# A change to a kernel

A Trainium2 kernel in raw Bass. Each change is traced through the code before it is run; then its result is given, and at the end why.

## The inputs

From the reference program:

~~~python
D_MODEL = 1024
BATCH = 1
SEQ = 256
DEPTH = 2
N_A_LAYERS = DEPTH // 2
N_B_LAYERS = DEPTH - N_A_LAYERS
A_HEADS = 16
A_HEAD_DIM = D_MODEL // A_HEADS
MOBA_BLOCK = 256
MOBA_TOPK = 3
MOBA_QCHUNK = 64
B_HEADS = 8
B_HEAD_DIM = D_MODEL // (2 * B_HEADS)
B_QBLOCK = 128
D_FF = 128 * (-(-8 * D_MODEL // (3 * 128)))
CONV_WIDTH = 3
ROPE_THETA = 500000.0
ROPE_FRACTION = 4
LN_EPS = 1e-5
SUBLN_EPS = 1e-5
DEEPNORM_ALPHA = (2 * DEPTH) ** 0.25
DEEPNORM_BETA = (8 * DEPTH) ** -0.25
kernel_name = "yoco_moba_diffattn_convffn_deepnorm"
_drawn_inputs = setup_inputs
def setup_inputs(seed: int = 0) -> dict:
    key = jax.random.key(seed)
    ks = jax.random.split(key, 16)
    D = D_MODEL
    f32 = jnp.float32
    nrm = lambda k, shape, s: jax.random.normal(k, shape, f32) * s
    x = jax.random.normal(ks[0], (BATCH, SEQ, D), f32)
    offsets = jax.random.randint(ks[1], (BATCH, 1), 0, 1024, dtype=jnp.int32)
    positions = offsets + jnp.arange(SEQ, dtype=jnp.int32)[None, :]
    qkv_scale = jnp.concatenate([jnp.ones((2 * D,), f32), jnp.full((D,), DEEPNORM_BETA, f32)])
    a_w_qkv = nrm(ks[2], (N_A_LAYERS, D, 3 * D), D ** -0.5) * qkv_scale
    a_w_o = nrm(ks[3], (N_A_LAYERS, D, D), D ** -0.5 * DEEPNORM_BETA)
    kv_scale = jnp.concatenate([jnp.ones((D,), f32), jnp.full((D,), DEEPNORM_BETA, f32)])
    w_kv_shared = nrm(ks[4], (D, 2 * D), D ** -0.5) * kv_scale
    b_w_q = nrm(ks[5], (N_B_LAYERS, D, D), D ** -0.5)
    b_w_o = nrm(ks[6], (N_B_LAYERS, D, D), D ** -0.5 * DEEPNORM_BETA)
    b_lambda = nrm(ks[7], (N_B_LAYERS, 4, B_HEAD_DIM), 0.1)
    b_subln_g = 1.0 + nrm(ks[8], (N_B_LAYERS, 2 * B_HEAD_DIM), 0.02)
    ln_g = 1.0 + nrm(ks[9], (DEPTH, 2, D), 0.02)
    ln_b = nrm(ks[10], (DEPTH, 2, D), 0.02)
    ffn_w_in = nrm(ks[11], (DEPTH, D, 2 * D_FF), D ** -0.5)
    ffn_conv_w = nrm(ks[12], (DEPTH, CONV_WIDTH, D_FF), CONV_WIDTH ** -0.5)
    ffn_conv_b = nrm(ks[13], (DEPTH, D_FF), 0.01)
    ffn_w_out = nrm(ks[14], (DEPTH, D_FF, D), D_FF ** -0.5 * DEEPNORM_BETA)
    return {"x": x, "positions": positions, "a_w_qkv": a_w_qkv, "a_w_o": a_w_o,
            "w_kv_shared": w_kv_shared, "b_w_q": b_w_q, "b_w_o": b_w_o,
            "b_lambda": b_lambda, "b_subln_g": b_subln_g, "ln_g": ln_g, "ln_b": ln_b,
            "ffn_w_in": ffn_w_in, "ffn_conv_w": ffn_conv_w, "ffn_conv_b": ffn_conv_b,
            "ffn_w_out": ffn_w_out}
def setup_inputs(seed=0):
    import zlib
    import numpy as np
    out = dict(_drawn_inputs(seed))
    spreads = {}
    factors = {'b_subln_g': 23.923, 'ffn_conv_b': 8.0}
    for name, (base, spread) in spreads.items():
        noise = np.random.default_rng([zlib.crc32(name.encode()), seed]).standard_normal(out[name].shape)
        drawn = base * np.exp(spread * noise) if base else spread * noise
        out[name] = __import__('jax').numpy.asarray(drawn.astype(out[name].dtype))
    for name, factor in factors.items():
        out[name] = (out[name] * factor).astype(out[name].dtype)
    return out
~~~

## The kernel

This version passes the check below. Parts that the changes do not touch are left out, as marked.

~~~python
import math
from contextlib import ExitStack
import concourse.bass as bass
import numpy as np
from concourse import mybir
F32 = mybir.dt.float32
F32R = mybir.dt.float32r
I32 = mybir.dt.int32
ALU = mybir.AluOpType
ACT = mybir.ActivationFunctionType
AX = mybir.AxisListType
P = 128
RAW_RING = 3
RING = 4
CHUNK = 2048
FIRST = 3
PIECES = 4
WARM_UP = (6, 2, 2)
X_ORDER = (0, 2, 1, 3)
BATCH, MOVED = 4, 14
HIDDEN = 4
MOVE_AHEAD = 6
COLUMNS = ((0, 0), (1, 0), (0, 1), (1, 1), (2, 0), (2, 1))
MASKED = -1e30
SUM_EPS = 1e-5
ROPE_THETA = 500000.0
TWO_PI = 2.0 * math.pi
ROUND = 1.5 * 2.0 ** 23
def two_pi_pieces():
    rest, pieces = TWO_PI, []
    for _ in range(3):
        e = math.floor(math.log2(rest)) - 11
        piece = math.floor(rest / 2.0 ** e) * 2.0 ** e
        pieces.append(piece)
        rest -= piece
    return pieces
STEPS = {
# ... lines 38 to 63 left out
PV_GROUPS = ((0, 1, 2, 3), (4, 5, 6, 7), (8, 9, 10, 11), (12, 13), (14, 15))
PAIR_GROUP = [n for n, heads in enumerate(PV_GROUPS) for _ in heads[::2]]
LAG = {"move": 3.0, "prob_move": 3.0}
TURN_FILLS = ("probT", "outT")
LANDING, FIRST_LANDING = (6.2, 5.6), {3: 9.5, 4: 12.5, 5: 15.5}
HOP = (0.57, 0.11)
PATIENCE = (
# ... lines 71 to 75 left out
TAKES = (
# ... lines 77 to 82 left out
def column(mat, g):
    return COLUMNS.index((mat, g))
def rank(cg):
    return sum(mat < 2 for mat, _ in COLUMNS[:cg])
def mixer_schedule(layer, first_chunk):
    A = layer == 0
    after = {}
    def add(step, *needs):
        after[step] = [n for n in needs if n in after]
    chunk = lambda cg, kt: first_chunk + 2 * cg + kt // 4
    ahead = [] if A else [("proj", 1, kt, 0) for kt in range(4)]
    if A:
        products = [("proj", 0, kt, st) for kt in range(8) for st in range(2)]
    else:
        products = [("proj", 0, kt, 0) for kt in range(8)] + ahead + [("proj", 0, kt, 1) for kt in range(8)]
    products += [("proj", 1, kt, st) for kt in range(4) for st in range(2) if ("proj", 1, kt, st) not in ahead]
    products += [("proj", 1, kt, st) for kt in range(4, 8) for st in range(2)]
    products += [("proj", cg, 4 * h + k, st) for cg in range(2, 6) for h in range(2) for st in range(2) for k in range(4)]
    products += [("wo", kt, st, half) for st in range(2) for half in range(2) for kt in range(4)]
    products += [("wo", kt, 0, half) for two in ((4, 5), (6, 7)) for half in range(2) for kt in two]
    products += [("wo", kt, 1, half) for kt in range(4, 6) for half in range(2)]
    products += [("wo", kt, 1, half) for half in range(2) for kt in range(6, 8)]
# ... lines 105 to 125 left out
    for cg, (mat, g) in enumerate(COLUMNS):
        for st in range(2):
# ... lines 128 to 178 left out
    for kt in range(8):
        for st in range(2):
# ... lines 181 to 235 left out
        engine, takes = STEPS[step[0]]
# ... lines 237 to 250 left out
        elif step[0] in ("qkT_out", "probT_out") or not A and step[0] == "out_lo":
            turn_bank_free = end[step]
    return order
def yoco_trunk(nc, x, positions, a_w_qkv, a_w_o, w_kv_shared, b_w_q, b_w_o, b_lambda, b_subln_g,
               ln_g, ln_b, ffn_w_in, ffn_conv_w, ffn_conv_b, ffn_w_out, out):
    SEQ, D = x.shape[1], x.shape[2]
    LAYERS = ln_g.shape[0]
    DFF = ffn_w_out.shape[1]
    ST, KT = SEQ // P, D // P
    FT = DFF // P
    GROUPS = FT // 2
    HALF = D // 2
    ALPHA = (2 * LAYERS) ** 0.25
    SCALE = 64 ** -0.5
    LAMBDA_INIT = 0.8 - 0.6 * math.exp(-0.3 * (LAYERS // 2))
    ROT = 8
    assert (SEQ, D, LAYERS, FT % 2) == (256, 1024, 2, 0)
    QKV_CHUNKS, WO_CHUNKS = 12, 4
    LAYER_CHUNKS = QKV_CHUNKS + WO_CHUNKS + 3 * GROUPS
    CHUNKS = LAYERS * LAYER_CHUNKS
    MAPS = 16
    POOL_SPLITS = {}
    for layer in range(LAYERS):
# ... lines 274 to 278 left out
    POOL_PARTS = [part for n in range(2 * LAYERS) for st in range(ST) for parts in POOL_SPLITS.get((n, st), ([], [])) for part in parts]
    POOL_CHUNKS = sorted({c for c, _ in POOL_PARTS})
    SHARED = LAYER_CHUNKS + 1
    BY_HALVES = [QKV_CHUNKS + WO_CHUNKS + 1, LAYER_CHUNKS, SHARED, LAYER_CHUNKS + QKV_CHUNKS + WO_CHUNKS + 1]
    def pool_count(c, half):
        return POOL_PARTS.index((c, half)) + 1
    def by_vector(c):
        return (c, 1) not in POOL_PARTS
# ... lines 287 to 290 left out
    def second_behind(i):
        if i == GROUPS - 1:
            return [GROUPS - 4, GROUPS - 3]
        return [i - 3] if i >= 3 else []
# ... lines 295 to 298 left out
    def ffn_chunk(layer, i, which):
        return layer * LAYER_CHUNKS + QKV_CHUNKS + WO_CHUNKS + ffn_order.index((i, which))
    IN_CHUNKS = {ffn_chunk(layer, i, h) for layer in range(LAYERS) for i in range(GROUPS) for h in range(2)}
    def raw_count(c):
        return sum(32 if n in IN_CHUNKS else 16 for n in range(c % RAW_RING, c + 1, RAW_RING))
    ffn_moves_ahead = {}
    for layer in range(LAYERS):
# ... lines 306 to 308 left out
    for layer in range(LAYERS):
# ... lines 310 to 317 left out
    def turned_column(layer, n):
        return [c for c in COLUMNS if c[0] < 2][n % 4], layer + n // 4
    def x_position(n, f):
        return X_ORDER.index(f) if n == 0 else f
    def pairs_of(n):
        return slice(PV_GROUPS[n][0] // 2, PV_GROUPS[n][-1] // 2 + 1)
    def pair_cols(n):
        pairs = len(PV_GROUPS[n]) // 2
        return group_bank(n)[:, 0:pairs * SEQ].rearrange("p (k q) -> p k q", k=pairs)
    def group_bank(n):
        return turn_bank if n == len(PV_GROUPS) - 1 else out_bank
    def proj_bank(cg, st):
        return wide[2 + st] if cg == 1 else wide[st]
    with ExitStack() as ctx:
        def sb(name, shape, dt=F32):
            return ctx.enter_context(nc.sbuf_tensor(name, shape, dt))
        def sem(name):
            return ctx.enter_context(nc.semaphore(name))
        raw = [sb(f"raw{s}", [P, CHUNK]) for s in range(RAW_RING)]
# ... lines 337 to 345 left out
        v_rows = sb("v_rows", [P, ST, D])
        oT_hi = sb("oT_hi", [P, KT, SEQ], F32R)
        oT_lo = sb("oT_lo", [P, KT, SEQ], F32R)
        zeros = oT_hi[:, 0:2, :].rearrange('p a q -> p (a q)')
        hT_hi = [oT_hi[:, 2 * b:2 * b + 2, :] for b in range(HIDDEN)]
        hT_lo = [oT_lo[:, 2 * b:2 * b + 2, :] for b in range(HIDDEN)]
        masked = sb("masked", [P, 2, 3 * P])
        probs = sb("probs", [P, 4, 3 * P])
        probsT = sb("probsT", [P, 4, 3 * P])
        probsT_A = [probsT[:, :, :].rearrange("p s k -> p (s k)"), spare[:, :]]
        neg_max = sb("neg_max", [P, 4, ST])
        sums = sb("sums", [P, 4, ST])
        recips = sb("recips", [P, 4, ST])
        head_rows = spare[:, 0:2 * SEQ].rearrange("p (a q) -> p a q", a=2)
        head_out = spare[:, 2 * SEQ:3 * SEQ].rearrange("p (s d) -> p s d", s=ST)
        squares = spare[:, 3 * SEQ:4 * SEQ].rearrange("p (s d) -> p s d", s=ST)
        mean_sq = sb("mean_sq", [P, 2, ST])
        rms_inv = sb("rms_inv", [P, 2, ST])
        conv = headT[0][:, 0:2, :]
# ... lines 365 to 406 left out
        def bank(name):
            return ctx.enter_context(nc.psum_tensor(name, [P, 512], F32))
# ... lines 409 to 412 left out
        side = [score_bank[0], score_bank[1], turn_bank, out_bank]
# ... lines 414 to 416 left out
        hi_done, lo_done, chunk_used = sem("hi_done"), sem("lo_done"), sem("chunk_used")
        x_in = [sem(f"x_in{f}") for f in range(2 * ST)]
        pos_in, small_in, norm_in, out_stored = sem("pos_in"), sem("small_in"), sem("norm_in"), sem("out_stored")
        consts_done = sem("consts_done")
        angle_done, sines_done, lam_dot_done, lam_exp_done = (
            sem("angle_done"), sem("sines_done"), sem("lam_dot_done"), sem("lam_exp_done"))
        pool_step, dve_step = sem("pool_step"), sem("dve_step")
        xT_filled, xhi_done, xlo_done = sem("xT_filled"), sem("xhi_done"), sem("xlo_done")
        x_pair_filled = sem("x_pair_filled")
        x_pair_hi_done, x_pair_lo_done = sem("x_pair_hi_done"), sem("x_pair_lo_done")
        cols_filled, cols_drained = sem("cols_filled"), sem("cols_drained")
        first_half_done, proj_drained, rope_done = sem("first_half_done"), sem("proj_drained"), sem("rope_done")
        turn_filled, turn_drained, turned_done = sem("turn_filled"), sem("turn_drained"), sem("turned_done")
        prob_turned, prob_moved = sem("prob_turned"), [sem(f"prob_moved{n}") for n in range(2)]
        moved = {(mat, g): sem(f"moved_{'qk'[mat]}{g}") for mat in range(2) for g in range(2)}
        scores_done, max_done, exp_done, norm_done = (
            sem("scores_done"), sem("max_done"), sem("exp_done"), sem("norm_done"))
        pv_done, squares_done, eps_done, mean_sq_done, rms_done, head_done = (
            sem("pv_done"), sem("squares_done"), sem("eps_done"), sem("mean_sq_done"), sem("rms_done"), sem("head_done"))
# ... lines 436 to 441 left out
        piece_in = [sem(f"piece_in{q}") for q in range(PIECES - 1)]
        hi_pieces, lo_pieces, pool_lo_done = sem("hi_pieces"), sem("lo_pieces"), sem("pool_lo_done")
# ... lines 444 to 446 left out
        def carried(part):
            return in_moved.rearrange("p a (j s t) -> p j s a t", j=4, s=ST)[:, part]
        def by_quarters(tile):
            return tile.rearrange("p (s a t) -> p s a t", s=ST, a=4)
        block = ctx.enter_context(nc.Block())
        @block.sync
        def _(sp):
            def load_x(f):
                st, half = divmod(f, 2)
                cols = slice(half * HALF, (half + 1) * HALF)
                sp.dma_start(xs[:, st, cols], x[0, st * P:(st + 1) * P, cols]).then_inc(x_in[f], 16)
            def load_small():
                sp.dma_start(lam_in[:, :, :], bass.AP(tensor=b_lambda.tensor, offset=b_lambda.offset,
                                                          ap=[[0, P], [64, 4], [1, 64]])
                               ).then_inc(small_in, 16)
                sp.dma_start(sub_g[:, :], b_subln_g[0].rearrange("(p o) -> p o", o=1)).then_inc(small_in, 16)
                for layer in range(LAYERS):
                    sp.dma_start(conv_rows[0:3 * FT, layer, :],
                                   ffn_conv_w[layer].rearrange("t (j p) -> (t j) p", p=P)).then_inc(small_in, 16)
                    sp.dma_start(conv_rows[3 * FT:4 * FT, layer, :],
                                   ffn_conv_b[layer].rearrange("(j p) -> j p", p=P)).then_inc(small_in, 16)
            load_x(0)
            def move(layer, cg):
                mat, g = COLUMNS[cg]
                sp.wait_ge(turned_done, 4 * layer + rank(cg) + 1)
                for a in range(4):
                    into = headT[1][:, 4 * g + a, :] if mat else headT[0][:, 4 * g:4 * g + 4, 64 * a:64 * a + 64]
                    sp.dma_start(into,
                                 turned[32 * a:32 * a + 32, rank(cg) % 2, :, :]).then_inc(moved[mat, g], 16)
            def prob_move(n):
                maps = min(BATCH, MOVED - BATCH * n)
                sp.wait_ge(prob_turned, BATCH * n + maps)
                if n == 1:
                    sp.wait_ge(prob_moved[0], 64)
                elif n >= 2:
                    sp.wait_ge(pv_done, BATCH * (n - 1))
                for a in range(4):
                    part = slice(a * maps * 3 * 32, (a + 1) * maps * 3 * 32)
                    sp.dma_start(probsT_A[n % 2][:, part],
                                 prob_stage[n][32 * a:32 * a + 32].rearrange("p b s k q -> p b (s k q)")
                                 ).then_inc(prob_moved[n % 2], 16)
            def in_move(layer, i):
                t = GROUPS * layer + i
                sp.wait_ge(in_turned, ST * t + ST)
                for a in range(4):
                    sp.dma_start(in_moved[:, a, :], turned[32 * a:32 * a + 32, t % 2, :, :]).then_inc(in_carried, 16)
            def load(c, *parts):
                if c in ffn_moves_ahead:
# ... lines 495 to 497 left out
                        move(layer, n)
                    else:
                        prob_move(n)
                if c >= RAW_RING and not by_vector(c - RAW_RING):
                    sp.wait_ge(pool_lo_done, pool_count(c - RAW_RING, 1))
                    if c - RAW_RING == SHARED:
                        sp.wait_ge(shared_lo_done, 1)
                elif c >= RAW_RING:
                    sp.wait_ge(lo_done, c - RAW_RING + 1)
                slot = c % RAW_RING
                for into, src in parts:
                    sp.dma_start(into(raw[slot][:, :]), src).then_inc(raw_in[slot], 16)
            for layer in range(LAYERS):
                base = layer * LAYER_CHUNKS
                for cg, (mat, g) in enumerate(COLUMNS):
                    if layer == 0:
                        w, col = a_w_qkv[0], mat * D + g * HALF
                    else:
                        w, col = (b_w_q[0], g * HALF) if mat == 0 else (w_kv_shared, (mat - 1) * D + g * HALF)
                    for h in range(2):
                        c = base + 2 * cg + h
                        src = w[4 * P * h:4 * P * (h + 1), col:col + HALF].rearrange("(k p) n -> p k n", p=P)
                        if c == 0:
                            for q in range(PIECES):
                                sp.dma_start(raw[c][:, q * HALF:(q + 1) * HALF],
                                             src[:, q, :]).then_inc(piece_in[q] if q < PIECES - 1 else raw_in[c], 16)
                                if q == 0:
                                    load_x(X_ORDER[1])
                            load_x(X_ORDER[2])
                            load_x(X_ORDER[3])
                        elif c < FIRST:
                            sp.dma_start(raw[c][:, 0:CHUNK // 2].rearrange("p (k n) -> p k n", k=2),
                                         src[:, 0:2, :]).then_inc(first_in[c], 16)
                            sp.dma_start(raw[c][:, CHUNK // 2:CHUNK].rearrange("p (k n) -> p k n", k=2),
                                         src[:, 2:4, :]).then_inc(raw_in[c], 16)
                        else:
# ... lines 534 to 543 left out
                def load_in(i):
                    for h in range(2):
                        load(ffn_chunk(layer, i, h),
                             *[(lambda r, w=w: r.rearrange("p (k w n) -> p k w n", k=4, w=2)[:, :, w, :],
                                w_in[:, 4 * h:4 * h + 4, w * DFF + i * 2 * P:w * DFF + (i + 1) * 2 * P]) for w in range(2)])
                def load_out(i):
                    load(ffn_chunk(layer, i, 2), (lambda r: r.rearrange("p (k n) -> p k n", k=2), w_out[:, 2 * i:2 * i + 2, :]))
# ... lines 551 to 559 left out
            for st in range(ST):
                for half in range(2):
                    cols = slice(half * HALF, (half + 1) * HALF)
                    sp.wait_ge(norm_x_done, 4 * (2 * LAYERS - 1) + 2 * st + half + 1)
                    sp.dma_start(out[0, st * P:(st + 1) * P, cols], xs[:, st, cols]).then_inc(out_stored, 16)
            sp.wait_ge(out_stored, 16 * 2 * ST)
        @block.gpsimd
        def _(pool):
# ... lines 568 to 575 left out
            def pool_link(ins):
                n_links[0] += 1
                ins.then_inc(pool_step, 1)
                pool.wait_ge(pool_step, n_links[0])
# ... lines 580 to 614 left out
            def pool_split_lo(c, half):
                if half == 0 and c in BY_HALVES:
                    pool.wait_ge(half_hi_done, BY_HALVES.index(c) + 1)
                else:
                    pool.wait_ge(hi_done, c + 1)
                part = slice(half * CHUNK // 2, (half + 1) * CHUNK // 2)
                nc.gpsimd.tensor_tensor(w_lo[c % RING][:, part], raw[c % RAW_RING][:, part],
                                        w_hi[c % RING][:, part].bitcast(F32), ALU.subtract).then_inc(pool_lo_done, 1)
            def load_norm(n):
                if n:
                    pool.wait_ge(norm_x_done, 4 * n)
                for tile, src in ((gain, ln_g), (shift, ln_b)):
                    pool.dma_start(tile[:, :], bass.AP(tensor=src.tensor, offset=src.offset + n * D,
                                                       ap=[[0, P], [1, D]])).then_inc(norm_in, 16)
# ... lines 629 to 661 left out
        def _(act):
# ... lines 663 to 665 left out
            def split_hi(c, half=None):
                if c >= CHUNKS:
                    return
                part = slice(0, CHUNK) if half is None else slice(half * CHUNK // 2, (half + 1) * CHUNK // 2)
                act.wait_ge(raw_in[c % RAW_RING], raw_count(c))
                if c >= RING:
                    act.wait_ge(chunk_used, c - RING + 1)
                ins = nc.scalar.activation(w_hi[c % RING][:, part], raw[c % RAW_RING][:, part], ACT.Copy)
                if half != 0:
                    ins.then_inc(hi_done, 1)
                elif c in BY_HALVES:
                    ins.then_inc(half_hi_done, 1)
            def xT_hi_part(n, fills=range(4)):
                for f in fills:
                    st, half = divmod(f, 2)
                    if n % 2 and f == 2:
                        act.wait_ge(x_pair_filled, n // 2 + 1)
                        nc.scalar.activation(xT_hi[:, 0:2, P:2 * P], side[2][:, 0:2 * P].rearrange("p (k q) -> p k q", k=2),
                                             ACT.Copy).then_inc(x_pair_hi_done, 1)
                        act.wait_ge(xT_filled, 4 * n + 3)
                        nc.scalar.activation(xT_hi[:, 2:4, P:2 * P], side[0][:, 0:2 * P].rearrange("p (k q) -> p k q", k=2),
                                             ACT.Copy).then_inc(xhi_done, 1)
                        continue
                    act.wait_ge(xT_filled, 4 * n + x_position(n, f) + 1)
                    nc.scalar.activation(xT_hi[:, 4 * half:4 * half + 4, st * P:(st + 1) * P],
                                         side[f][:, :].rearrange("p (k q) -> p k q", k=4),
                                         ACT.Copy).then_inc(xhi_done, 1)
            def first_piece(c, q):
                if c == 0:
                    act.wait_ge(piece_in[q] if q < PIECES - 1 else raw_in[c], 16)
                else:
                    act.wait_ge(first_in[c] if q < PIECES // 2 else raw_in[c], 16)
                part = slice(q * CHUNK // PIECES, (q + 1) * CHUNK // PIECES)
                nc.scalar.activation(w_hi[c][:, part], raw[c][:, part], ACT.Copy).then_inc(
                    hi_pieces if q < PIECES - 1 else hi_done, 1)
            for c in range(FIRST):
                for q in range(PIECES):
                    if c == 0 and q < 2:
                        xT_hi_part(0, X_ORDER[q:q + 1])
                    elif c == 1 and q == 0:
                        xT_hi_part(0, X_ORDER[2:4])
                    first_piece(c, q)
            act.wait_ge(angle_done, 1)
            nc.scalar.activation(sines[:, 0], angle[:, :, :], ACT.Sin)
            nc.scalar.activation(sines[:, 1], angle[:, :, :], ACT.Sin, scale=0.5).then_inc(sines_done, 1)
            for layer in range(LAYERS):
                base = layer * LAYER_CHUNKS
                for kind, m, *rest in schedule[layer]["ACT"]:
                    if kind == "split_hi":
                        split_hi(m, rest[0])
                    elif kind == "drain":
# ... lines 717 to 722 left out
                        dst = rows[mat][:, st, :] if mat < 2 else v_rows[:, st, g * HALF:(g + 1) * HALF]
                        nc.scalar.activation(dst, proj_bank(m, st)[:, :], ACT.Copy).then_inc(proj_drained, 1)
                    elif kind == "exp":
                        if layer == 0 and m == 0:
# ... lines 727 to 748 left out
                    elif kind == "probT_out":
                        act.wait_ge(turn_filled, fill_of[(layer, "probT", m)] + 1)
                        act.wait_ge(pv_done, MAPS + m - 1 if layer else 2 * BATCH)
                        into = probsT[:, m % 2, :] if layer else spare[:, m % BATCH * 3 * P:(m % BATCH + 1) * 3 * P]
                        nc.scalar.activation(into, turn_bank[:, 0:3 * P], ACT.Copy).then_inc(turn_drained, 1)
                    elif kind == "pv_out":
                        act.wait_ge(pv_done, MAPS + m + 1)
                        if m >= 2:
                            act.wait_ge(head_done, m - 1)
                        nc.scalar.activation(head_rows[:, m % 2, :], out_bank[:, 0:SEQ],
                                             ACT.Copy).then_inc(head_rows_done, 1)
                    elif kind == "square":
                        act.wait_ge(head_rows_done, m + 1)
# ... lines 762 to 765 left out
                    elif kind == "out_hi" and layer == 0:
                        act.wait_ge(pv_done, PV_GROUPS[m][-1] + 1)
                        nc.scalar.activation(oT_hi[:, pairs_of(m), :], pair_cols(m), ACT.Copy).then_inc(ohi_done, 1)
                    elif kind == "out_hi":
                        act.wait_ge(turn_filled, fill_of[(1, "outT", m)] + 1)
# ... lines 771 to 777 left out
                def taps(i):
                    t = GROUPS * layer + i
                    act.wait_ge(in_carried, 64 * (t + 1))
                    for tt in range(2):
                        if t > 0:
                            act.wait_ge(conv_done, 2 * t + tt - 1)
                        nc.scalar.activation(by_quarters(up[:, tt, :]), carried(tt), ACT.Copy)
                        nc.scalar.activation(by_quarters(conv[:, tt, :]), carried(tt), ACT.Identity,
                                             scale=conv_cols[:, layer, 2 * FT + 2 * i + tt:2 * FT + 2 * i + tt + 1],
                                             bias=conv_cols[:, layer, 3 * FT + 2 * i + tt:3 * FT + 2 * i + tt + 1]
                                             ).then_inc(tap_done, 1)
                def make_gelu(i):
                    t = GROUPS * layer + i
                    for tt in range(2):
                        act.wait_ge(conv_done, 2 * t + tt + 1)
                        if t > 0:
                            act.wait_ge(hidden_done, 2 * t + tt - 1)
                        nc.scalar.activation(gelu[:, tt, :], conv[:, tt, :], ACT.Gelu_apprx_tanh).then_inc(gelu_done, 1)
                def make_h_hi(i):
                    for tt in range(2):
                        act.wait_ge(hidden_done, 2 * (GROUPS * layer + i) + tt + 1)
                        if tt == 0 and i >= HIDDEN:
                            act.wait_ge(chunk_used, ffn_chunk(layer, i - HIDDEN, 2) + 1)
                        nc.scalar.activation(hT_hi[i % HIDDEN][:, tt, :], hidden[:, tt, :], ACT.Copy).then_inc(hhi_done, 1)
                for i in range(GROUPS):
                    split_hi(ffn_chunk(layer, i, 0) + RING)
# ... lines 804 to 832 left out
        def _(dve):
            steps = {"n": 0}
            def link(ins):
                steps["n"] += 1
                ins.then_inc(dve_step, 1)
                dve.wait_ge(dve_step, steps["n"])
            def split_lo(c, half=None):
# ... lines 840 to 844 left out
                else:
                    dve.wait_ge(hi_done, c + 1)
                count = 1
                if c in POOL_CHUNKS and half == 1:
# ... lines 849 to 856 left out
            def split_shared_lo():
                part = slice(0, CHUNK // 2)
                dve.wait_ge(half_hi_done, BY_HALVES.index(SHARED) + 1)
                nc.vector.tensor_tensor(w_lo[SHARED % RING][:, part], raw[SHARED % RAW_RING][:, part],
                                        w_hi[SHARED % RING][:, part].bitcast(F32), ALU.subtract).then_inc(shared_lo_done, 1)
            def xT_lo_part(n, fills):
                for f in fills:
                    if n % 2 and f == 2:
                        for pair, lo_done_now in enumerate((x_pair_lo_done, xlo_done)):
                            tiles = slice(2 * pair, 2 * pair + 2)
                            dve.wait_ge(*((x_pair_hi_done, n // 2 + 1) if pair == 0 else (xhi_done, 4 * n + 3)))
                            nc.vector.tensor_tensor(xT_lo[:, tiles, P:2 * P],
                                                    side[2 - 2 * pair][:, 0:2 * P].rearrange("p (k q) -> p k q", k=2),
                                                    xT_hi[:, tiles, P:2 * P].bitcast(F32), ALU.subtract).then_inc(lo_done_now, 1)
                        continue
                    dve.wait_ge(xhi_done, 4 * n + x_position(n, f) + 1)
                    st, half = divmod(f, 2)
                    part = (slice(None), slice(4 * half, 4 * half + 4), slice(st * P, (st + 1) * P))
                    nc.vector.tensor_tensor(xT_lo[part], side[f][:, :].rearrange("p (k q) -> p k q", k=4),
                                            xT_hi[part].bitcast(F32), ALU.subtract).then_inc(xlo_done, 1)
            def residual(n, st, half):
                add_residual(n, st, half)
                statistics(st, half)
            def statistics(st, half):
                nc.vector.bn_stats(stats[:, st, half, :], xs[:, st, half * HALF:(half + 1) * HALF]).then_inc(stats_done, 1)
            def add_residual(n, st, half):
                part = xs[:, st, half * HALF:(half + 1) * HALF]
                if (st, half) == (1, 1):
                    dve.wait_ge(chunk_used, (n // 2) * LAYER_CHUNKS + (QKV_CHUNKS + WO_CHUNKS if n % 2 == 0
                                                                       else LAYER_CHUNKS))
                else:
                    dve.wait_ge(y_done, 3 * n + 2 * st + half + 1)
                link(nc.vector.scalar_tensor_tensor(part, part, ALPHA, wide[2 * st + half][:, :], ALU.mult, ALU.add))
# ... lines 890 to 902 left out
                    return
                link(last)
                dve.wait_ge(std_done, ST * n + st + 1)
                for half in range(2):
                    cols = slice(half * HALF, (half + 1) * HALF)
                    nc.vector.scalar_tensor_tensor(xs[:, st, cols], xs[:, st, cols], std_inv[:, st:st + 1],
                                                   shift[:, cols], ALU.mult, ALU.add).then_inc(norm_x_done, 1)
            nc.vector.memset(zeros[:, :].bitcast(F32), 0.0).then_inc(zeros_done, 1)
            def first_piece(c, q):
                dve.wait_ge(*((hi_pieces, (PIECES - 1) * c + q + 1) if q < PIECES - 1 else (hi_done, c + 1)))
                part = slice(q * CHUNK // PIECES, (q + 1) * CHUNK // PIECES)
                nc.vector.tensor_tensor(w_lo[c][:, part], raw[c][:, part], w_hi[c][:, part].bitcast(F32),
                                        ALU.subtract).then_inc(lo_pieces if q < PIECES - 1 else lo_done, 1)
            for c in range(FIRST):
                for q in range(PIECES):
                    if c == 0 and q < 2:
                        xT_lo_part(0, X_ORDER[q:q + 1])
                    elif c == 1 and q == 0:
                        xT_lo_part(0, X_ORDER[2:4])
                    first_piece(c, q)
            dve.wait_ge(sines_done, 1)
            link(nc.vector.tensor_tensor(small[:, :, :], sines[:, 1], sines[:, 1], ALU.mult))
            for h in range(2):
                nc.vector.tensor_scalar(cos2[:, :, h * ROT:(h + 1) * ROT], small[:, :, :], -2.0, 1.0, ALU.mult, ALU.add)
                last = nc.vector.tensor_scalar(sin2[:, :, h * ROT:(h + 1) * ROT], sines[:, 0], 2.0 * h - 1.0, None,
                                               ALU.mult)
            link(last)
            dve.wait_ge(consts_done, 5)
            for layer in range(LAYERS):
# ... lines 932 to 940 left out
                            def over_heads(table, a, b):
                                return table[:, st, a:b].unsqueeze(1).broadcast_to([P, KT, b - a])
# ... lines 943 to 1058 left out
                def turn_in(i, st):
                    t = GROUPS * layer + i
                    dve.wait_ge(*((in_rows_done, t + 1) if st == 0 else (chunk_used, ffn_chunk(layer, i, 1) + 1)))
                    if st == 0 and t >= 2:
                        dve.wait_ge(in_carried, 64 * (t - 1))
                    bank = (wide[0:2] if i == 0 else in_banks[(i - 1) % 2])[st]
                    into = turned[:, t % 2, :, :].rearrange("p b (j s t) -> p b j s t", j=4, s=ST)
                    nc.vector.transpose(into[:, :, :, st, :], bank[:, :].rearrange("p (j f b) -> p b j f", j=4, b=4)
                                        ).then_inc(in_turned, 1)
                def make_hidden(i, tt):
                    t = GROUPS * layer + i
                    dve.wait_ge(gelu_done, 2 * t + tt + 1)
                    if t > 0:
                        dve.wait_ge(hhi_done, 2 * t + tt - 1)
                    nc.vector.tensor_tensor(by_quarters(hidden[:, tt, :]), by_quarters(gelu[:, tt, :]), carried(2 + tt),
                                            ALU.mult).then_inc(hidden_done, 1)
                def make_h_lo(i, tt):
                    dve.wait_ge(hhi_done, 2 * (GROUPS * layer + i) + tt + 1)
                    nc.vector.tensor_tensor(hT_lo[i % HIDDEN][:, tt, :], hidden[:, tt, :],
                                            hT_hi[i % HIDDEN][:, tt, :].bitcast(F32), ALU.subtract).then_inc(hlo_done, 1)
                def add_taps(i):
                    for tt in range(2):
                        dve.wait_ge(tap_done, 2 * (GROUPS * layer + i) + tt + 1)
                        link(nc.vector.scalar_tensor_tensor(conv[:, tt, 1:SEQ], up[:, tt, 0:SEQ - 1],
                                                            conv_cols[:, layer, FT + 2 * i + tt:FT + 2 * i + tt + 1],
                                                            conv[:, tt, 1:SEQ], ALU.mult, ALU.add))
                        nc.vector.scalar_tensor_tensor(conv[:, tt, 2:SEQ], up[:, tt, 0:SEQ - 2],
                                                       conv_cols[:, layer, 2 * i + tt:2 * i + tt + 1],
                                                       conv[:, tt, 2:SEQ], ALU.mult, ALU.add).then_inc(conv_done, 1)
                for i in range(GROUPS):
                    turn_in(i, 0)
# ... lines 1090 to 1137 left out
        def _(pe):
            def product(dst, a_hi, a_lo, b_hi, b_lo, start, stop):
                nc.tensor.matmul(dst, a_hi, b_hi, start=start, stop=False, skip_group_check=True)
                nc.tensor.matmul(dst, a_hi, b_lo, start=False, stop=False, skip_group_check=True)
                return nc.tensor.matmul(dst, a_lo, b_hi, start=False, stop=stop, skip_group_check=True)
            def x_transposes(n, fills=range(4)):
                for f in fills:
                    st, half = divmod(f, 2)
                    if n == 0:
                        pe.wait_ge(x_in[f], 16)
                        pe.wait_ge(consts_done, 1)
                    else:
                        pe.wait_ge(norm_x_done, 4 * (n - 1) + f + 1)
                    for k in range(4):
                        into = side[f][:, k * P:(k + 1) * P]
                        if n % 2 and f == 2:
                            into = side[2 - k // 2 * 2][:, k % 2 * P:(k % 2 + 1) * P]
                        last = nc.tensor.transpose(into, xs[:, st, (4 * half + k) * P:(4 * half + k + 1) * P], ident[:, :])
                        if n % 2 and f == 2 and k == 1:
                            last.then_inc(x_pair_filled, 1)
                    last.then_inc(xT_filled, 1)
            pe.wait_ge(zeros_done, 1)
            for n, products in enumerate(WARM_UP):
                for _ in range(products):
                    nc.tensor.matmul(wide[3][:, :], zeros[:, 0:P], zeros[:, :], start=True, stop=True)
                if n < 2:
                    x_transposes(0, X_ORDER[n:n + 1])
            for layer in range(LAYERS):
                base = layer * LAYER_CHUNKS
                for kind, m, *rest in schedule[layer]["PE"]:
                    j = MAPS * layer + m
                    if kind == "proj":
                        cg, (kt, st) = m, rest
                        c = base + 2 * cg + kt // 4
                        if layer and (cg, kt, st) in ((0, 0, 0), (1, 0, 0)):
                            x_transposes(2 * layer, (1,) if cg == 0 else (2, 3))
                        if layer == 0 and (cg, kt, st) == (0, 2, 1):
                            x_transposes(0, X_ORDER[2:4])
                        if cg == 0 and kt % 4 == 0:
                            pe.wait_ge(xlo_done, 8 * layer + x_position(2 * layer, 2 * st + kt // 4) + 1)
                        if c < FIRST and kt % 4 < PIECES - 1:
                            pe.wait_ge(lo_pieces, (PIECES - 1) * c + kt % 4 + 1)
                        elif c == SHARED and kt % 4 == 0:
                            pe.wait_ge(shared_lo_done, 1)
                        elif (c, kt % 4 // 2) in POOL_PARTS:
                            if kt % 2 == 0:
                                pe.wait_ge(pool_lo_done, pool_count(c, kt % 4 // 2))
                        elif c == SHARED + 1:
                            if kt % 2 == 0:
                                pe.wait_ge(lo_done, c + 1)
                        elif c < FIRST or kt % 4 == 0:
# ... lines 1189 to 1199 left out
                    elif kind == "scores":
# ... lines 1201 to 1211 left out
                        def heads_of(r, tile):
                            kT = headT[1][r, 4 * g:4 * g + 4, :].rearrange("p a (t c) -> p t a c", t=4)[:, tile % 4]
                            if layer == 0 and 2 * tile < MOVED:
                                kT = kT.rearrange("p a (n i) -> p n a i", i=8)
                                kT = [kT[:, 0:4], kT]
                            else:
                                kT = kT.rearrange("p a (s q) -> p s a q", s=ST)
                                kT = [kT[:, 0], kT]
                            return headT[0][r, tile, :].rearrange("p (n s) -> p s n", s=ST), kT
                        heads = [(slice(64 * (h % 2), 64 * (h % 2) + 64), 2 * m + h // 2, score_banks[h]) for h in range(4)]
                        for two in (heads[0:2], heads[2:4]):
# ... lines 1223 to 1225 left out
                            for r, tile, scores in two:
                                qT, kT = heads_of(r, tile)
                                nc.tensor.matmul(scores[:, P:3 * P], qT[:, 1, :], kT[1], start=True,
                                                 stop=True).then_inc(scores_done, 1)
                    elif kind == "probT":
                        n = fill_of[(layer, "probT", m)]
# ... lines 1232 to 1238 left out
                    elif kind == "pv":
# ... lines 1240 to 1248 left out
                        if layer == 0:
# ... lines 1250 to 1259 left out
                            for n, head in enumerate(PV_GROUPS[m][::2]):
# ... lines 1261 to 1267 left out
                                for h in range(2):
                                    col = 64 * (head + h)
                                    nc.tensor.matmul(part[h][:, P:SEQ], v_rows[:, 1, col:col + 64],
                                                     turned_probs[:, (head + h) % 4, 2], start=False, stop=True,
                                                     skip_group_check=True).then_inc(pv_done, 1)
                        else:
                            pT = probsT[:, m % 2, :]
# ... lines 1275 to 1371 left out
_INS = ["x", "positions", "a_w_qkv", "a_w_o", "w_kv_shared", "b_w_q", "b_w_o", "b_lambda", "b_subln_g", "ln_g",
        "ln_b", "ffn_w_in", "ffn_conv_w", "ffn_conv_b", "ffn_w_out"]
def kernel(**inputs):
# ... lines 1375 to 1378 left out
    for name in _INS:
        a = np.ascontiguousarray(inputs[name])
        arrays[f"in_{name}"] = a
        args.append(nc.dram_tensor(f"in_{name}", a.shape, mybir.dt.from_np(a.dtype), kind="ExternalInput").ap())
    shape = inputs["x"].shape
    args.append(nc.dram_tensor("out_0", shape, F32, kind="ExternalOutput").ap())
# ... lines 1385 to 1388 left out
~~~

## The check

Each version is built for the chip and then run in the instruction-level simulator with its race detector on. The run must end, and the outputs must be finite and agree with the reference within bounds. A version can fail by a data race, a semaphore race, a deadlock, NaN or inf, wrong values, a read of memory that it has not written, or a refusal by the build. The simulator fills memory that was never written with NaN and refuses most reads of bytes that still belong to an earlier tile. The race detector takes semaphore waits and drains, with what follows from them, as order. Queue order serves between TensorE's matmuls and transposes, except in the row-tile case below; on another engine it does not order a compute instruction's write after an earlier compute instruction's read, whatever the distance. It also counts as data races, when nothing orders them, two engines on one PSUM bank and 32-partition quadrant, reads included; two matmuls from different row tiles of one tiling mode into one bank and quadrant; and two Pool instructions in which different Q7 cores both read or both write the same 16 partitions, the cores being counted from each operand's start partition. A wait on an engine's compute instruction covers its earlier compute instructions. Most reads of SBUF or PSUM bytes last written under another tensor's name are refused, padding included.

## Change 1, to the kernel above

~~~diff
--- before.py
+++ after.py
@@ -15,7 +15,7 @@
 CHUNK = 2048
 FIRST = 3
 PIECES = 4
-WARM_UP = (6, 2, 2)
+WARM_UP = (5, 2)
 X_ORDER = (0, 2, 1, 3)
 BATCH, MOVED = 4, 14
 HIDDEN = 4
@@ -92,7 +92,8 @@
     chunk = lambda cg, kt: first_chunk + 2 * cg + kt // 4
     ahead = [] if A else [("proj", 1, kt, 0) for kt in range(4)]
     if A:
-        products = [("proj", 0, kt, st) for kt in range(8) for st in range(2)]
+        products = [("proj", 0, kt, st) for kt, st in ((0, 0), (1, 0), (2, 0), (0, 1), (1, 1), (2, 1), (3, 0), (3, 1))]
+        products += [("proj", 0, kt, st) for kt in range(4, 8) for st in range(2)]
     else:
         products = [("proj", 0, kt, 0) for kt in range(8)] + ahead + [("proj", 0, kt, 1) for kt in range(8)]
     products += [("proj", 1, kt, st) for kt in range(4) for st in range(2) if ("proj", 1, kt, st) not in ahead]
@@ -352,6 +353,7 @@
         masked = sb("masked", [P, 2, 3 * P])
         probs = sb("probs", [P, 4, 3 * P])
         probsT = sb("probsT", [P, 4, 3 * P])
+        first_xT = probs[:, 0, 0:SEQ]
         probsT_A = [probsT[:, :, :].rearrange("p s k -> p (s k)"), spare[:, :]]
         neg_max = sb("neg_max", [P, 4, ST])
         sums = sb("sums", [P, 4, ST])
@@ -423,6 +425,7 @@
         pool_step, dve_step = sem("pool_step"), sem("dve_step")
         xT_filled, xhi_done, xlo_done = sem("xT_filled"), sem("xhi_done"), sem("xlo_done")
         x_pair_filled = sem("x_pair_filled")
+        first_xT_done, first_raw_used = sem("first_xT_done"), sem("first_raw_used")
         x_pair_hi_done, x_pair_lo_done = sem("x_pair_hi_done"), sem("x_pair_lo_done")
         cols_filled, cols_drained = sem("cols_filled"), sem("cols_drained")
         first_half_done, proj_drained, rope_done = sem("first_half_done"), sem("proj_drained"), sem("rope_done")
@@ -504,6 +507,8 @@
                         sp.wait_ge(shared_lo_done, 1)
                 elif c >= RAW_RING:
                     sp.wait_ge(lo_done, c - RAW_RING + 1)
+                if c == RAW_RING:
+                    sp.wait_ge(first_raw_used, 1)
                 slot = c % RAW_RING
                 for into, src in parts:
                     sp.dma_start(into(raw[slot][:, :]), src).then_inc(raw_in[slot], 16)
@@ -521,7 +526,7 @@
                             for q in range(PIECES):
                                 sp.dma_start(raw[c][:, q * HALF:(q + 1) * HALF],
                                              src[:, q, :]).then_inc(piece_in[q] if q < PIECES - 1 else raw_in[c], 16)
-                                if q == 0:
+                                if q == 1:
                                     load_x(X_ORDER[1])
                             load_x(X_ORDER[2])
                             load_x(X_ORDER[3])
@@ -698,12 +703,15 @@
                 part = slice(q * CHUNK // PIECES, (q + 1) * CHUNK // PIECES)
                 nc.scalar.activation(w_hi[c][:, part], raw[c][:, part], ACT.Copy).then_inc(
                     hi_pieces if q < PIECES - 1 else hi_done, 1)
-            for c in range(FIRST):
+            xT_hi_part(0, X_ORDER[0:1])
+            first_piece(0, 1)
+            first_piece(0, 2)
+            xT_hi_part(0, X_ORDER[1:2])
+            first_piece(0, 3)
+            for c in range(1, FIRST):
                 for q in range(PIECES):
-                    if c == 0 and q < 2:
-                        xT_hi_part(0, X_ORDER[q:q + 1])
-                    elif c == 1 and q == 0:
-                        xT_hi_part(0, X_ORDER[2:4])
+                    if c == 1 and q < 2:
+                        xT_hi_part(0, X_ORDER[2 + q:3 + q])
                     first_piece(c, q)
             act.wait_ge(angle_done, 1)
             nc.scalar.activation(sines[:, 0], angle[:, :, :], ACT.Sin)
@@ -909,16 +917,24 @@
                                                    shift[:, cols], ALU.mult, ALU.add).then_inc(norm_x_done, 1)
             nc.vector.memset(zeros[:, :].bitcast(F32), 0.0).then_inc(zeros_done, 1)
             def first_piece(c, q):
-                dve.wait_ge(*((hi_pieces, (PIECES - 1) * c + q + 1) if q < PIECES - 1 else (hi_done, c + 1)))
+                dve.wait_ge(*((hi_pieces, (PIECES - 1) * c + q) if q < PIECES - 1 else (hi_done, c + 1)))
                 part = slice(q * CHUNK // PIECES, (q + 1) * CHUNK // PIECES)
                 nc.vector.tensor_tensor(w_lo[c][:, part], raw[c][:, part], w_hi[c][:, part].bitcast(F32),
                                         ALU.subtract).then_inc(lo_pieces if q < PIECES - 1 else lo_done, 1)
-            for c in range(FIRST):
+            def copy_first_xT(st):
+                dve.wait_ge(xT_filled, x_position(0, 2 * st) + 1)
+                nc.vector.tensor_copy(first_xT[:, st * P:(st + 1) * P], side[2 * st][:, 0:P]).then_inc(first_xT_done, 1)
+            copy_first_xT(0)
+            xT_lo_part(0, X_ORDER[0:1])
+            first_piece(0, 1)
+            first_piece(0, 2)
+            copy_first_xT(1)
+            xT_lo_part(0, X_ORDER[1:2])
+            first_piece(0, 3)
+            for c in range(1, FIRST):
                 for q in range(PIECES):
-                    if c == 0 and q < 2:
-                        xT_lo_part(0, X_ORDER[q:q + 1])
-                    elif c == 1 and q == 0:
-                        xT_lo_part(0, X_ORDER[2:4])
+                    if c == 1 and q < 2:
+                        xT_lo_part(0, X_ORDER[2 + q:3 + q])
                     first_piece(c, q)
             dve.wait_ge(sines_done, 1)
             link(nc.vector.tensor_tensor(small[:, :, :], sines[:, 1], sines[:, 1], ALU.mult))
@@ -1160,8 +1176,8 @@
             for n, products in enumerate(WARM_UP):
                 for _ in range(products):
                     nc.tensor.matmul(wide[3][:, :], zeros[:, 0:P], zeros[:, :], start=True, stop=True)
-                if n < 2:
-                    x_transposes(0, X_ORDER[n:n + 1])
+                if n == 0:
+                    x_transposes(0, X_ORDER[0:1])
             for layer in range(LAYERS):
                 base = layer * LAYER_CHUNKS
                 for kind, m, *rest in schedule[layer]["PE"]:
@@ -1171,12 +1187,22 @@
                         c = base + 2 * cg + kt // 4
                         if layer and (cg, kt, st) in ((0, 0, 0), (1, 0, 0)):
                             x_transposes(2 * layer, (1,) if cg == 0 else (2, 3))
+                        if layer == 0 and (cg, kt, st) == (0, 2, 0):
+                            x_transposes(0, X_ORDER[1:2])
                         if layer == 0 and (cg, kt, st) == (0, 2, 1):
                             x_transposes(0, X_ORDER[2:4])
-                        if cg == 0 and kt % 4 == 0:
+                        if layer == 0 and cg == 0 and kt == 0:
+                            pe.wait_ge(first_xT_done, st + 1)
+                            pe.wait_ge(piece_in[0], 16)
+                            last = nc.tensor.matmul(proj_bank(cg, st)[:, :], first_xT[:, st * P:(st + 1) * P], raw[c][:, 0:HALF],
+                                                    start=True, stop=False, skip_group_check=True)
+                            if st == 1:
+                                last.then_inc(first_raw_used, 1)
+                            continue
+                        if cg == 0 and (kt == 1 if layer == 0 and kt < 4 else kt % 4 == 0):
                             pe.wait_ge(xlo_done, 8 * layer + x_position(2 * layer, 2 * st + kt // 4) + 1)
                         if c < FIRST and kt % 4 < PIECES - 1:
-                            pe.wait_ge(lo_pieces, (PIECES - 1) * c + kt % 4 + 1)
+                            pe.wait_ge(lo_pieces, (PIECES - 1) * c + kt % 4)
                         elif c == SHARED and kt % 4 == 0:
                             pe.wait_ge(shared_lo_done, 1)
                         elif (c, kt % 4 // 2) in POOL_PARTS:
~~~

### Trace

1. Hunks in order.
 - `WARM_UP = (5, 2)`: fewer matmuls into `wide[3]`.
 - The layer-0 `products` list: cg 0 goes (0,0),(1,0),(2,0),(0,1),(1,1),(2,1),(3,0),(3,1), then kt 4..7.
 - `first_xT = probs[:, 0, 0:SEQ]`: an F32 alias, [128, 256].
 - New semaphores `first_xT_done` and `first_raw_used`.
 - `load`: for c == 3, an added wait on `first_raw_used`.
 - `load_x(X_ORDER[1])` is issued after piece q == 1 instead of q == 0.
 - ScalarE start: x fill 0, pieces 1 and 2, x fill 2, piece 3; then chunks 1 and 2, with the remaining fills at c == 1, q 0 and 1. Piece 0 of chunk 0 is dropped.
 - VectorE start: the same order, with `copy_first_xT(0)` and `copy_first_xT(1)` reading `side[0]` and `side[2]`. The `hi_pieces` threshold loses its +1.
 - TensorE: only transpose 0 in the warm-up; transpose 2 at product (0,2,0); kt == 0 becomes one F32 matmul; the `lo_pieces` threshold loses its +1; the `xlo_done` wait moves to kt 1.

2. `hi_pieces` counts. ScalarE increments at (0,1) → 1, (0,2) → 2, (1,0) → 3, (1,1) → 4, (1,2) → 5, (2,0) → 6, (2,2) → 8. VectorE waits for 3c + q: (0,1) 1, (0,2) 2, (1,0) 3, (2,2) 8. They match. Piece 3 goes through `hi_done`: 1, 2, 3 for c = 0, 1, 2, as before.

3. `lo_pieces` counts. VectorE increments in the same order, so (0,1) gives 1 and (0,2) gives 2. TensorE waits for 3c + kt%4: kt 1 → 1, kt 2 → 2, kt 4 → 3, kt 6 → 5, and for c = 2 at cg 1: 6, 7, 8. At cg 0, kt 0 never reaches this wait because of `continue`. The counts agree.

4. Could the TensorE order deadlock?
 - (0,0,0) needs `first_xT_done` 1, which VectorE gives after `xT_filled` 1, from the warm-up transpose. It also needs `piece_in[0]` 16, a DMA with no wait in front.
 - (1,0) needs `xlo_done` ≥ 0 + 0 + 1 = 1 and `lo_pieces` 1. ScalarE reaches both before it waits for fill 2.
 - (2,0) first issues transpose f = 2 into `side[2]`, giving `xT_filled` 2, then needs `lo_pieces` 2. ScalarE's piece 2 comes before its fill-2 wait, so there is no cycle.
 - (0,1) needs `first_xT_done` 2, which follows `xT_filled` ≥ `x_position(0, 2)` + 1 = 2.
 - (1,1) needs `xlo_done` 2. (2,1) issues transposes f = 1 and f = 3, `xT_filled` 3 and 4.
 - (3,0) needs `lo_done` 1, from piece 3 after fill 2.
 - (4,0) needs `xlo_done` 3 and `lo_pieces` 3; (4,1) needs `xlo_done` 4, produced at c == 1, q == 1.
 The chain advances throughout.

5. Raw slot 0. The new matmul reads `raw[0][:, 0:HALF]` directly. Chunk 3 reuses slot 0, and `load` now has `sp.wait_ge(first_raw_used, 1)`, incremented by the st == 1 matmul; that covers the earlier st == 0 one on TensorE. The other three pieces are covered by `lo_done` ≥ 1, VectorE's last read, which itself follows `hi_done` 1. Ordered.

6. Unwritten reads. `w_hi[0]` and `w_lo[0]` columns 0:512 are no longer written for chunk 0. Their only printed reader would be kt 0, which now uses raw. `first_xT` is written by `tensor_copy` per st half and read behind `first_xT_done` st + 1. It is part of `probs` under the same name. A later softmax write to `probs` depends on scores, which TensorE issues after these matmuls; the exact lines for exp are left out. Nothing here is read unwritten.

7. Operands of the new matmul. The stationary operand is F32 [128, 128], the moving one F32 [128, 512], and the output is 512 fp32, one bank. Both inputs are F32, so no mixed dtype arises. `start=True` on kt 0 clears the bits of the bank, and the later kt 1 products in the same `proj_bank(0, st)` accumulate; their start flag stands in lines left out. `wide[0]` and `wide[1]` are separate banks, so interleaving st does no harm. Mathematically the full fp32 product replaces three split ones.

8. Who reads `side[0]` after the first transpose? ScalarE's first call `xT_hi_part(0, X_ORDER[0:1])` has f = 0:
 `act.wait_ge(xT_filled, 4 * n + x_position(n, f) + 1)`, i.e. `xT_filled` ≥ 1, then reads `side[0][:, :]`.
 VectorE's `copy_first_xT(0)` has
 `dve.wait_ge(xT_filled, x_position(0, 2 * st) + 1)`, also ≥ 1, then reads `side[2 * st][:, 0:P]`, i.e. `side[0]`.
 Both touch all 128 partitions of one bank. Is there an order between them? VectorE does not wait for `xhi_done` before the copy; that wait comes only in the following `xT_lo_part`. Does ScalarE wait for `first_xT_done`? Its waits in this stretch are `xT_filled`, `piece_in` and `raw_in`; `first_xT_done` is waited for only by TensorE. VectorE's earlier memset and `zeros_done` come before the transpose and order nothing after it.

9. Is read against read a fault? The check counts two engines on one PSUM bank and quadrant as a race, reads included. The Trainium skill's PSUM page agrees: a ScalarE read with a VectorE read on one bank and quadrant raises the collision error, and colliding reads return wrong data. Both engines are released by the same increment, so overlap is likely in time as well as unordered.

10. Second instance: fill f = 2. ScalarE waits for `xT_filled` ≥ 2 and reads `side[2]`; `copy_first_xT(1)` waits for `xT_filled` ≥ 2 and reads `side[2]`. ScalarE arrives there after pieces 1 and 2. VectorE's copy follows its own piece 2, which waits for `hi_pieces` 2, so it follows ScalarE's piece 2 but not its fill-2 read. Unordered again.
 The old code had VectorE read a side bank only behind `xhi_done`, so every ScalarE read came first; the new copies lack that wait.

11. Remaining hunks. Moving `load_x` only changes timing, since each x part has its own semaphore. Fewer warm-ups leave `wide[3]` use unchanged. `X_ORDER[2 + q:3 + q]` gives f = 1 at q 0 and f = 3 at q 1 on both engines, which matches the transposes' order.

12. Weighing. Counts, the slot reuse and the wait graph close. The PSUM sharing of step 8 stays open: no semaphore orders VectorE's copy of `side[0]` with ScalarE's read of the same bank. It is met almost at the start of the kernel, ahead of any numeric comparison, and holds for every schedule since no order exists. The forecast is a data race on a PSUM bank.

Verdict before the run: it fails with a data race (chance of passing: 4 in 100).

### Result

The version failed with a data race.

~~~text
PsumBankConflict: PSUM bank conflict (core 0): Activation READ(score0) and the earlier DVE READ(score0) both use PSUM bank 4, partitions 0-31, and nothing orders them: the earlier instruction is DVE instruction #2 and engine Activation is only synchronized with DVE instructions through #1.
Prior Instruction I-1772 : DVE TensorCopy wait:S[xT_filled]>=1 out=[dt.float32@probs_set:[[1536, 128], [1, 128]]] in=[dt.float32@score0_set:[[512, 128], [1, 128]]]  update:S[first_xT_done]++1
Current Instruction I-653 : ACT Activation wait:S[xT_filled]>=1 out=[dt.float32r@xT_set:[[4096, 128], [256, 4], [1, 128]]] in=[dt.float32@score0_set:[[512, 128], [1, 512]], 0, 1, 0] func=ActivationFunctionType.Copy  update:S[xhi_done]++1
~~~

## Trying a fix

Step 8 found it: `score0`, bank 4, is `side[0]`; the DVE TensorCopy (I-1772) and the Activation (I-653) both wait only for `xT_filled` 1. Step 10 names the same slip on `side[2]`. ScalarE must await `first_xT_done`; VectorE awaiting `xhi_done` would hold back the first product.

~~~diff
--- before.py
+++ after.py
@@ -693,4 +693,6 @@
                         continue
                     act.wait_ge(xT_filled, 4 * n + x_position(n, f) + 1)
+                    if n == 0 and f % 2 == 0:
+                        act.wait_ge(first_xT_done, f // 2 + 1)
                     nc.scalar.activation(xT_hi[:, 4 * half:4 * half + 4, st * P:(st + 1) * P],
                                          side[f][:, :].rearrange("p (k q) -> p k q", k=4),
~~~

ScalarE's reads of `side[0]` and `side[2]` now follow the copies, counts 1 and 2. Neither wait closes a cycle: the first copy needs only `xT_filled` 1, and the second needs `hi_pieces` 2, raised before ScalarE's fill 2. VectorE's later subtraction still waits for `xhi_done`. A hidden fault remains possible in the aliased `probs`, the plain F32 product, or the start flag of kt 1 in lines left out, but a pass is likely. Chance of passing: 87 in 100.

The patched version passed the check.

The pass confirms that no race is left at the two early bank reads and that the added waits close no cycle in the simulator; the patched version was not run on a chip. The patch cures the fault and keeps the whole change. ScalarE's first fill now stands behind the first copy, and its fill 2 also stands behind VectorE's `first_piece(0, 2)`, which precedes `copy_first_xT(1)`.

## Why change 1 failed

The check's rule decides it: two engines on one PSUM bank and quadrant need an order, reads included. Before the change, VectorE's first reads of these banks waited for `xhi_done`, so ScalarE's reads came first.

The Trainium skill's PSUM page says that overlapping ScalarE and VectorE reads there raise `PSUM_COLLISION` and mostly return wrong data. One increment releases both, so harm on a chip is likely; not run.

The trace in hindsight. The forecast was right, for the real cause. Steps 8 and 9 decided it and hold.

Step 10 has one false claim: "The old code had VectorE read a side bank only behind `xhi_done`". For odd `n` and `f == 2`, the first pair, in `side[2]`, is read behind `x_pair_hi_done`. The claim holds for the n = 0 reads at issue. Step 4's "ScalarE reaches both" is loose: VectorE raises `xlo_done` 1 and `lo_pieces` 1, behind ScalarE's fill 0 and piece 1, so its conclusion stands.

Step 10's second conflict, on `side[2]`, is not in the message; the patched version orders it too, but no run tested that wait alone. Step 6 on later writes to `probs` and step 7 on the start flag of kt 1 rested on left-out lines. The patched version keeps those parts, and its pass settles them for the simulator.

To carry over. When a change adds a read of a PSUM bank that another engine also accesses in the same 32-partition quadrant, check that waits or drains, or what follows from them, order the two accesses, reads included: one shared "filled" semaphore orders each after the writer, not the readers against each other.
